# A change to a kernel

A Trainium2 kernel in raw Bass for eight cores. Each change is traced through the code before it is run; then its result is given, and at the end why.

## The reference

~~~python
import jax, jax.numpy as jnp
from jax import lax
import numpy as np
D_MODEL = 2048
BATCH = 2
SEQ = 8192
DEPTH = 2
N_MIXERS = 2
CONV_WIDTH = 3
CHUNK = 128
SG_GROUPS = 8
SG_WIDTH = D_MODEL
D_FF = 5632
RMS_EPS = 1e-5
N_A = (DEPTH + 1) // 2
N_B = DEPTH // 2
kernel_name = "hybrid_shortconv_spatialgate_convffn"
def rmsnorm(x, g):
    xf = x.astype(jnp.float32)
    inv = lax.rsqrt(jnp.mean(xf * xf, axis=-1, keepdims=True) + RMS_EPS)
    return (xf * inv).astype(x.dtype) * g
def causal_dwconv3(x, w):
    s = x.shape[1]
    xp = jnp.pad(x, ((0, 0), (CONV_WIDTH - 1, 0), (0, 0)))
    return xp[:, :s] * w[0] + xp[:, 1:s + 1] * w[1] + xp[:, 2:s + 2] * w[2]
def short_conv_mixer(h, w_in, w_conv, w_out):
    bcx = jnp.einsum('bsd,de->bse', h, w_in)
    gb, gc, xs = jnp.split(bcx, 3, axis=-1)
    y = gb * causal_dwconv3(gc * xs, w_conv)
    return jnp.einsum('bsd,de->bse', y, w_out)
def spatial_gating_mixer(h, w_in, v_norm, w_s, b_s, w_out):
    bsz, s, _ = h.shape
    z = jax.nn.gelu(jnp.einsum('bsd,de->bse', h, w_in))
    u, v = jnp.split(z, 2, axis=-1)
    v = rmsnorm(v, v_norm)
    n_chunks = s // CHUNK
    vr = v.reshape(bsz, n_chunks, CHUNK, SG_GROUPS, SG_WIDTH // SG_GROUPS)
    mask = jnp.tril(jnp.ones((CHUNK, CHUNK), dtype=w_s.dtype))
    ws = w_s * mask
    mixed = jnp.einsum('hts,bnshc->bnthc', ws, vr) + b_s.T[None, None, :, :, None]
    gate = mixed.reshape(bsz, s, SG_WIDTH)
    return jnp.einsum('bsd,de->bse', u * gate, w_out)
def conv_ffn(h, w_up, conv_w, conv_b, w_down):
    up = jnp.einsum('bsd,df->bsf', h, w_up)
    up = causal_dwconv3(up, conv_w) + conv_b
    g, a = jnp.split(up, 2, axis=-1)
    return jnp.einsum('bsf,fd->bsd', jax.nn.silu(g) * a, w_down)
def setup_inputs(seed: int = 0) -> dict:
    key = jax.random.key(seed)
    ks = jax.random.split(key, 20)
    f32 = jnp.float32
    D = D_MODEL
    def nrm(k, shape, scale):
        return jax.random.normal(k, shape, f32) * scale
    def gain(k, shape):
        return 1.0 + 0.02 * jax.random.normal(k, shape, f32)
    return {
        "x": nrm(ks[0], (BATCH, SEQ, D), 1.0),
        "a_norm": gain(ks[1], (N_A, D)),
        "a_in": nrm(ks[2], (N_A, D, 3 * D), D ** -0.5),
        "a_conv": nrm(ks[3], (N_A, CONV_WIDTH, D), CONV_WIDTH ** -0.5),
        "a_out": nrm(ks[4], (N_A, D, D), D ** -0.5),
        "b_norm": gain(ks[5], (N_B, D)),
        "b_in": nrm(ks[6], (N_B, D, 2 * SG_WIDTH), D ** -0.5),
        "b_vnorm": gain(ks[7], (N_B, SG_WIDTH)),
        "b_ws": nrm(ks[8], (N_B, SG_GROUPS, CHUNK, CHUNK), CHUNK ** -0.5),
        "b_bs": gain(ks[9], (N_B, SG_GROUPS, CHUNK)),
        "b_out": nrm(ks[10], (N_B, SG_WIDTH, D), SG_WIDTH ** -0.5),
        "f_norm": gain(ks[11], (DEPTH, D)),
        "f_up": nrm(ks[12], (DEPTH, D, 2 * D_FF), D ** -0.5),
        "f_conv_w": nrm(ks[13], (DEPTH, CONV_WIDTH, 2 * D_FF), CONV_WIDTH ** -0.5),
        "f_conv_b": nrm(ks[14], (DEPTH, 2 * D_FF), 0.01),
        "f_down": nrm(ks[15], (DEPTH, D_FF, D), D_FF ** -0.5),
        "final_norm": gain(ks[16], (D,)),
    }
def reference(x, a_norm, a_in, a_conv, a_out, b_norm, b_in, b_vnorm, b_ws, b_bs, b_out,
              f_norm, f_up, f_conv_w, f_conv_b, f_down, final_norm):
    for i in range(DEPTH):
        j = i // N_MIXERS
        if i % N_MIXERS == 0:
            h = rmsnorm(x, a_norm[j])
            x = x + short_conv_mixer(h, a_in[j], a_conv[j], a_out[j])
        else:
            h = rmsnorm(x, b_norm[j])
            x = x + spatial_gating_mixer(h, b_in[j], b_vnorm[j], b_ws[j], b_bs[j], b_out[j])
        h = rmsnorm(x, f_norm[i])
        x = x + conv_ffn(h, f_up[i], f_conv_w[i], f_conv_b[i], f_down[i])
    return rmsnorm(x, final_norm)
~~~

## The kernel

This version passes the check below. Parts that the changes do not touch are left out, as marked.

~~~python
from collections import deque
from contextlib import ExitStack
import numpy as np
import concourse.bass as bass
import concourse.mybir as mybir
from concourse.bass_utils import run_bass_kernel_spmd
F32 = mybir.dt.float32
BF16 = mybir.dt.bfloat16
AF = mybir.ActivationFunctionType
ALU = mybir.AluOpType
D = 2048
DFF = 5632
NCH = 16
NFC = 44
NQ = 22
# ... lines 16 to 23 left out
N = 344
NN = 342
# ... lines 26 to 29 left out
G_A, G_F0, G_B, G_F1, G_FIN, VN = 0, 16, 32, 48, 64, 80
# ... lines 31 to 35 left out
class Sched:
# ... lines 37 to 44 left out
    def need(self, eng, tok):
# ... lines 46 to 48 left out
        if self.waited[eng].get(sem, 0) >= val:
            return
        self.waited[eng][sem] = val
        self.streams[eng].append(("wait", sem, val))
    def op(self, eng, fn, reads=(), writes=(), dma=False):
        best = {}
        for k in reads:
            t = self.last_w.get(k)
            if t is not None and best.get(t[0], (0, 0))[1] < t[1]:
                best[t[0]] = t
        for k in writes:
            t = self.last_w.get(k)
            if t is not None and best.get(t[0], (0, 0))[1] < t[1]:
                best[t[0]] = t
            for t in self.readers.get(k, {}).values():
                if best.get(t[0], (0, 0))[1] < t[1]:
                    best[t[0]] = t
        if dma:
            i = self.dma_next[eng]
            self.dma_next[eng] = i + 1 if i + 1 < NSP[eng][1] else NSP[eng][0]
            if self.dma_val[i]:
                t = (f"d{i}", self.dma_val[i], "dma")
                if best.get(t[0], (0, 0))[1] < t[1]:
                    best[t[0]] = t
        for t in best.values():
            self.need(eng, t)
        if not dma:
            self.cnt[eng] += 1
            tok = ("e_" + eng, self.cnt[eng], eng)
            inc = 1
        else:
            self.dma_val[i] += 16
            tok = (f"d{i}", self.dma_val[i], "dma")
            inc = 16
        self.streams[eng].append(("op", fn, tok[0], inc))
        for k in writes:
            self.last_w[k] = tok
            self.readers[k] = {}
        for k in reads:
            self.readers.setdefault(k, {})[tok[0]] = tok
        return tok
class Mem:
    def __init__(self, nc, S):
        self.nc, self.S, self.live, self.n = nc, S, [], 0
    def new(self, name, off, cols, dt, gran):
        return Buf(self, name, off, cols, dt, gran)
class Buf:
    def __init__(self, M, name, off, cols, dt, gran):
# ... lines 97 to 103 left out
        S = M.S
# ... lines 105 to 129 left out
        M.live = keep + [self]
    def __getitem__(self, ix):
        return self.t[ix]
    def k(self, c0, c1):
        return [(self.id, i) for i in range(c0 // self.gran, (c1 - 1) // self.gran + 1)]
def build_program():
    nc = bass.Bass("TRN2", target_bir_lowering=False)
    S = Sched()
    M = Mem(nc, S)
    es = ExitStack()
    def dram(name, shape, kind="ExternalInput", dt=F32):
        return nc.dram_tensor(name, shape, dt, kind=kind).ap()
    xh = dram("xh", [128, NCH, L])
    xa = dram("xa", [128, NCH * L])
    cst_d = dram("cst", [128, NCST])
    bsb_d = dram("bsb", [128, 1024])
    wst_d = dram("wst", [128, 1024])
    wmask_d = dram("wmask", [128, 1024])
    a_in_d = dram("a_in", [16, 128, 6144])
    a_out_d = dram("a_out", [8, 128, 4096])
    f_up_d = dram("f_up", [2 * NQ * 2, 128, 4096])
    f_dn_d = dram("f_dn", [2 * NCH, 128, 5632])
    b_u_d = dram("b_u", [8, 128, 4096])
    b_v_d = dram("b_v", [8, 128, 4096])
    b_o_d = dram("b_o", [8, 128, 4096])
    out_d = dram("out", [128, NCH, TOK], kind="ExternalOutput")
# ... lines 156 to 161 stand in the diff
    ps = es.enter_context(nc.psum_tensor("ps", [128, 4096], F32))
    rr = {"bank": 0}
    def nbank():
        b = rr["bank"]
        rr["bank"] = (b + 1) % 8
        return b
    def pk(b):
# ... lines 169 to 174 left out
    R = M.new("R", 3936, 2056, F32, 2)
    A0 = 12160
    ones16 = M.new("onesb", A0 + 129344, 128, BF16, 128)
    S.op("sp", lambda e: e.dma_start(out=cst[:, :], in_=cst_d), writes=cst.k(0, NCST), dma=True)
    S.op("dve", lambda e: e.memset(ones32[:, :], 1.0), writes=ones32.k(0, 128))
    S.op("dve", lambda e: e.memset(ones16[:, :], 1.0), writes=ones16.k(0, 128))
    S.op("dve", lambda e: e.memset(epsb[:, :], EPS), writes=epsb.k(0, 1))
    CK = cst.k(0, 1)
    def cc(col):
        return cst[:, col:col + 1]
    def mm(bank, n, pairs, reads, start=True, stop=True, col0=0):
# ... lines 186 to 193 left out
    def load(buf, c0, c1, src, reads=(), eng="sp", view=None):
        o = buf[:, c0:c1] if view is None else view
        S.op(eng, lambda e: e.dma_start(out=o, in_=src), reads=list(reads), writes=buf.k(c0, c1), dma=True)
    def store(dst, buf, c0, c1, writes, view=None, eng="sp"):
        i = buf[:, c0:c1] if view is None else view
        S.op(eng, lambda e: e.dma_start(out=dst, in_=i), reads=buf.k(c0, c1), writes=list(writes), dma=True)
    def cast(dst, src, key):
        S.op("pool", lambda e: e.dma_start(out=dst, in_=src), writes=[key], dma=True)
    def act(out, in_, func, reads, writes, **kw):
        S.op("act", lambda e: e.activation(out=out, in_=in_, func=func, **kw), reads=reads, writes=writes)
    def tt(eng, out, a, b, op, reads, writes):
        S.op(eng, lambda e: e.tensor_tensor(out=out, in0=a, in1=b, op=op), reads=reads, writes=writes)
    def stt(out, a, scalar, b, op0, op1, reads, writes):
        S.op("dve", lambda e: e.scalar_tensor_tensor(out=out, in0=a, scalar=scalar, in1=b, op0=op0, op1=op1),
             reads=reads, writes=writes)
    def rstd_of(bank, n, t0):
        act(R[:, t0:t0 + n], bk(bank, 0, n), AF.Sqrt, [pk(bank)] + epsb.k(0, 1), R.k(t0, t0 + n),
            scale=1.0 / D, bias=epsb[:, 0:1])
        S.op("dve", lambda e: e.reciprocal(out=R[:, t0:t0 + n], in_=R[:, t0:t0 + n]),
             reads=R.k(t0, t0 + n), writes=R.k(t0, t0 + n))
# ... lines 214 to 257 left out
    def a_xload(w, eng="sp"):
        t0, t1 = AX[w]
# ... lines 260 to 267 left out
        load(s, 0, 6144, a_in_d[j], eng="pool")
# ... lines 269 to 271 left out
    def a_norm(w):
        t0, t1 = AX[w]
# ... lines 274 to 280 left out
        def sqb(g):
# ... lines 282 to 284 left out
            for c in range(4 * g, 4 * g + 4):
                r = st[c]
                S.op("pe", lambda e, r=r, c=c: e.matmul(bk(b, 0, n), ones16[:, :], r[:, 0:n], start=(c == 0), stop=(c == NCH - 1)),
                     reads=r.k(0, n) + ones16.k(0, 128), writes=[pk(b)])
# ... lines 289 to 301 left out
    bg = deque()
    def ahead(loads, works, depth):
        def first():
            for f in loads[:depth]:
                f()
# ... lines 307 to 311 left out
    def pump(n):
        while n > 0 and bg:
            bg.popleft()()
            n -= 1
    ytile = {}
    def a_unit(j, w, each=None, fine=False):
        t0, n = AWIN[w]
        n2 = n + 2
        c0 = t0 - 2
        p, wi = w // 2, w % 2
        if (p, j) not in ytile:
            ytile[p, j] = M.new("y", Y0 + p * YT + j * YS, 2 * n, BF16, n)
        bks = [nbank() for _ in range(3)]
        bgb, bgc, bxs = bks
        s = wload[j]
        hr = [k for c in range(NCH) for k in hAk(c, c0, c0 + n2)]
        if fine:
            for kk in range(NCH):
                for part, b in enumerate(bks):
                    S.op("pe", lambda e, part=part, b=b, kk=kk: e.matmul(
                        bk(b, 0, n2), s[:, (part * 16 + kk) * 128:(part * 16 + kk + 1) * 128], hA[:, kk * L + c0:kk * L + c0 + n2],
                        start=(kk == 0), stop=(kk == NCH - 1)), reads=s.k(0, 1) + hAk(kk, c0, c0 + n2), writes=[pk(b)])
        else:
            for part in (2, 1, 0):
                b = bks[part]
# ... lines 337 to 343 stand in the diff
        tt("dve", t2[:, 0:n2], bk(bgc, 0, n2), t1[:, 0:n2], ALU.mult, [pk(bgc)] + tk[0], tk[1])
        act(t3[:, 0:n], t2[:, 2:n2], AF.Identity, tk[1] + CK, tk[2], scale=cc(AC + j * 3 + 2))
        for tap in (1, 0):
            stt(t3[:, 0:n], t2[:, tap:tap + n], cc(AC + j * 3 + tap), t3[:, 0:n], ALU.mult, ALU.add, tk[1] + tk[2] + CK, tk[2])
        yb = ytile[p, j]
        o = wi * n
        tt("dve", yb[:, o:o + n], bk(bgb, 2, n2), t3[:, 0:n], ALU.mult, [pk(bgb)] + tk[2], yb.k(o, o + n))
# ... lines 351 to 359 left out
    a_unit(0, 0, fine=True)
# ... lines 361 to 363 left out
    a_unit(1, 0)
    for f in sqs[2:] + hs:
        f()
    todo = deque()
    def each(k):
        for _ in range(k):
            if todo:
                todo.popleft()()
    for w in range(1, 6):
        a_xload(w + 2) if w + 2 < 6 else None
        if w + 1 < 6:
# ... lines 375 to 381 stand in the diff
    PZ = A0 + 77056
    wo = []
    def wo_place(i):
        wo.append(M.new("wo", PZ + (2 - i) * 8192, 4096, BF16, 4096))
        load(wo[i], 0, 4096, wo_d[i], reads=[("wo", i)], eng="act")
    for j in range(3, NCH):
        if j == NCH - 1:
            wo_place(0)
            wo_place(1)
        for w in range(6):
            a_unit(j, w)
        if j + 3 < NCH:
# ... lines 394 to 403 stand in the diff
        def blk(b, kk):
            return hp[:, (b * 8 + kk) * N:(b * 8 + kk + 1) * N]
        def bkey(b, kk):
            return hp.k((b * 8 + kk) * N, (b * 8 + kk + 1) * N)
        hv = hp[:, 0:56 * N].rearrange("p (b k n) -> p b k n", k=8, n=N)
        got = {}
        def fetch(kk):
            for c in (kk, kk + 8):
# ... lines 412 to 436 stand in the diff
        a, b = tiles[T]
        n = b - a
        cs = [2 * cp + ci for cp in cps for ci in range(2)]
        pend = {}
        rr["bank"] = (rr["bank"] + 1) // 2 * 2 % 8
        same = wins[0][1] == wins[1][1]
        xd = len(xb) - 2
        def xload(c):
            q = ring("xb", xb)
            load(q, 0, n, xs_d[si][:, c, a:b], reads=xkeys(si, c, a, b))
            pend[c] = q
        for i in range(xd):
            xload(cs[i])
        for i, c in enumerate(cs):
            if i % 2 == 0:
                s, done = get_w(c // 2)
            if i + xd < NCH:
                xload(cs[i + xd])
# ... lines 455 to 457 left out
            for (w0, wn, rd, rk) in wins:
                bb = nbank()
                bbs.append(bb)
                mm(bb, wn, [(s[:, (ci * 16 + kk) * 128:(ci * 16 + kk + 1) * 128], rd(kk)) for kk in range(NCH)],
                   s.k(0, 1) + [k for kk in range(NCH) for k in rk(kk)])
            if i == 0:
                while late:
                    late.pop(0)()
            if same:
# ... lines 467 to 469 left out
                tt("dve", xv, xv, ps[:, bb * 512:bb * 512 + 1024].rearrange("p (b c) -> p b c", c=512)[:, :, 0:wn], ALU.add,
                   xc.k(0, n) + [pk(bb), pk(bb + 1)], xc.k(0, n))
            for (w0, wn, rd, rk), bb in [] if same else zip(wins, bbs):
                o = w0 - a
                tt("dve", xc[:, o:o + wn], xc[:, o:o + wn], bk(bb, 0, wn), ALU.add, xc.k(0, n) + [pk(bb)], xc.k(0, n))
            stat_add(i == 0, xc[:, 0:n], xc.k(0, n), n, sq, acc)
            store(xs_d[si + 1][:, c, a:b], xc, 0, n, [("x", si + 1, T, c)], eng="act")
            if i % 2 == 1:
                done()
# ... lines 479 to 501 stand in the diff
    fup = {}
    def fup_h(p):
        fup["h", p] = M.new("h", A0 + p * 38528, 56 * N, BF16, N)
# ... lines 505 to 513 stand in the diff
        o = ZT + 16512
        fup["S"] = {}
        for i, nm in enumerate(("s1", "s4", "s5", "c21", "c12", "X")):
            fup["S"][nm] = M.new(nm, o + i * 1376, N, F32, N)
        fup["mo"] = [M.new("mo", o + 8256 + i * 2752, 4 * NN, BF16, 2 * NN) for i in range(2)]
    def wcomb(slot, stg, w):
        def b(i):
            return slot[:, i * w:(i + 1) * w]
        def kk(i):
            return slot.k(i * w, (i + 1) * w)
        b12, k12 = stg[:, 0:w], stg.k(0, w)
        b21, k21 = stg[:, w:2 * w], stg.k(w, 2 * w)
        todo = []
        for o, u, uk, v, vk, op in ((4, b21, k21, b(0), kk(0), ALU.subtract), (2, b(0), kk(0), b(1), kk(1), ALU.add), (6, b21, k21, b(1), kk(1), ALU.add),
# ... lines 528 to 538 stand in the diff
        def __init__(self, l, n, q, ty, p):
            self.l, self.n, self.q, self.ty, self.p = l, n, q, ty, p
            self.slot, self.hp = fup["wA"][(2 * q + ty) % 2], fup["h", p]
            b0 = 4 * (n % 2)
            self.bA, self.bB, self.bC, self.bD = b0, b0 + 1, b0 + 2, b0 + 3
            i = q % 11
            self.j = 22 * (q // 11) + i
            if ty == 0:
                self.T = fup["Tg"][2 * p:2 * p + 2]
            else:
                k = fmul["s"] = (fmul["s"] + 1) % 2
                self.T = fup["Ta"][2 * k:2 * k + 2]
        def prod(self, bank, wb, hb, start):
            slot, hp = self.slot, self.hp
            mm(bank, N, [(slot[:, wb * 1024 + kk * 128:wb * 1024 + (kk + 1) * 128], hp[:, (hb * 8 + kk) * N:(hb * 8 + kk + 1) * N]) for kk in range(8)],
               slot.k(wb * 1024, wb * 1024 + 1024) + hp.k(hb * 8 * N, (hb + 1) * 8 * N), start, True)
        def copy(self, nm, bank):
            q = fup["S"][nm]
            act(q[:, :], bk(bank, 0, N), AF.Copy, [pk(bank)], q.k(0, N))
        def comb(self, o, a, b, op):
            o, a, b = [fup["S"][i] for i in (o, a, b)]
            tt("pool", o[:, :], a[:, :], b[:, :], op, a.k(0, N) + b.k(0, N), o.k(0, N))
# ... lines 561 to 563 left out
        def view(self, jj):
            bb = self.bA if jj == 0 else self.bC
            T = self.T[jj]
            return (T, T[:, 0:684].rearrange("p (b c) -> p b c", c=NN), self.j + 11 * jj + NFC * self.ty,
                    ps[:, bb * 512:bb * 512 + 1024].rearrange("p (b c) -> p b c", c=512), [pk(bb), pk(bb + 1)])
        def tap(self, jj):
            T, Tv, ch, v, k = self.view(jj)
            act(Tv, v[:, :, 2:N], AF.Identity, k + CK, T.k(0, 1), scale=cc(FW[self.l] + ch * 3 + 2), bias=cc(FB[self.l] + ch))
        def taps(self, jj):
            T, Tv, ch, v, k = self.view(jj)
            for t in (1, 0):
                stt(Tv, v[:, :, t:t + NN], cc(FW[self.l] + ch * 3 + t), Tv, ALU.mult, ALU.add, k + T.k(0, 1) + CK, T.k(0, 1))
        def silu(self, jj):
            if self.ty == 0:
                T = self.T[jj]
                act(T[:, 0:684], T[:, 0:684], AF.Silu, T.k(0, 1), T.k(0, 1))
    def up_mult(s):
        mo = fup["mo"][fmul["n"] % 2]
        fmul["n"] += 1
        for jj in range(2):
            Tg, Ta = fup["Tg"][2 * s.p + jj], s.T[jj]
            tt("pool", mo[:, jj * 684:(jj + 1) * 684], Tg[:, 0:684], Ta[:, 0:684], ALU.mult, Tg.k(0, 1) + Ta.k(0, 684), mo.k(jj * 684, (jj + 1) * 684))
        for jj in range(2):
            j = s.j + 11 * jj
            store(mq_d[s.p][:, j, :], mo, jj * 684, (jj + 1) * 684, [("m", s.p, j)])
    def f_up(l, hook, casts):
# ... lines 590 to 596 stand in the diff
                sets += [(q, ty, p) for ty in range(2) for p in range(3)]
        left = {}
        for (q, ty, p) in sets:
            left[2 * q + ty] = left.get(2 * q + ty, 0) + 1
        loaded = 2
        todo = deque()
        prev = prev2 = None
        for idx, (q, ty, p) in enumerate(sets):
            u = 2 * q + ty
            s = Set(l, idx, q, ty, p)
            s.prod(s.bB, 4, 3, True)
            s.copy("s4", s.bB)
            if prev:
                prev.into(prev.bD, "X")
            s.prod(s.bA, 2, 4, True)
            if prev:
                prev.tap(1)
            s.copy("s1", s.bA)
# ... lines 615 to 620 stand in the diff
            while late:
                rr["bank"] = 6
                late.pop(0)()
            s.copy("s5", s.bC)
            s.comb("s4", "s4", "s5", ALU.subtract)
# ... lines 626 to 631 stand in the diff
            if prev:
                prev.silu(1)
# ... lines 634 to 649 stand in the diff
                loaded += 1
            if left[u] == 0 and casts:
                cast(*casts.pop(0))
            hook(len(sets) - 1 - idx)
        prev.into(prev.bD, "X")
        prev.tap(1)
        prev.taps(0)
        prev.silu(0)
        if prev2.ty == 1:
# ... lines 659 to 663 left out
    MROW = 2 * NN
    MB = 60192
    WDN = A0 + 120384
    def m_piece(p, h):
        off = A0 + MB * (p % 2) + (38304 if h else 0)
# ... lines 669 to 702 left out
    def f_down(l, si, after, last_x=None):
        xbs = [M.new("xb", A0 + 154176 + i * 2752, 684, F32, 684) for i in range(3)]
        sq = M.new("sq", A0 + 162432, 684, F32, 684)
# ... lines 706 to 718 left out
        for n in range(NS):
# ... lines 720 to 722 left out
            for h in range(2):
                if n == 0 and h == 0:
                    for cut in ((0, 28), (28, 42), (42, 44)):
                        js = order[cut[0]:cut[1]]
                        rk = []
                        for j in js:
                            mb = fdn["m", p, 1 if j >= 28 else 0]
                            rk += mb.k((j - (28 if j >= 28 else 0)) * MROW, (j - (28 if j >= 28 else 0)) * MROW + 1)
                        def fn(e, js=js, w=w, b=b, rows=[m_row(0, j, 0, NN) for j in js]):
                            ins = None
                            for j, r in zip(js, rows):
                                ins = e.matmul(bk(b, 0, NN), w[:, j * 128:(j + 1) * 128], r, start=(j == 0), stop=(j == 43))
                            return ins
                        S.op("pe", fn, reads=rk + w.k(0, 1), writes=[pk(b)])
                else:
                    mm(b + h, NN, [(w[:, j * 128:(j + 1) * 128], m_row(p, j, h * NN, (h + 1) * NN)) for j in range(NFC)], w.k(0, 1) + m_keys(p))
            if n + 1 < NS:
                xload(n + 1)
            while late:
                rr["bank"] = 2 * ((n + 2) % 4)
                late.pop(0)()
            acc = accs[p % 2]
            X = xbuf[n]
            xk = X.k(0, 684)
            xv = X[:, 0:684].rearrange("p (b c) -> p b c", c=NN)
            tt("dve", xv, xv, ps[:, b * 512:b * 512 + 1024].rearrange("p (b c) -> p b c", c=512)[:, :, 0:NN], ALU.add,
               xk + [pk(b), pk(b + 1)], xk)
# ... lines 750 to 755 stand in the diff
            if c == NCH - 1:
                late.append(lambda acc=acc, p=p: (stat_fin(acc, 684, FS[p]), after(p, -1)))
                if p == 2 and last_x is not None:
                    rr["bank"] = 2 * ((n + 2) % 4)
                    late.pop(0)()
            if p < 2 and c == 3:
                for h in range(2):
                    m_piece(p + 1, h)
                    rows = (0, 7, 14, 21, 28) if h == 0 else (28, 36, 44)
                    for r0, r1 in zip(rows, rows[1:]):
# ... lines 766 to 809 stand in the diff
        n = (b - a) // 2
        wins = [(a + wi * n, n, (lambda kk, wi=wi, n=n, T=T: ytile[T, kk][:, wi * n:wi * n + n]),
                 (lambda kk, wi=wi, n=n, T=T: ytile[T, kk].k(wi * n, wi * n + n))) for wi in range(2)]
        proj(T, AT, seq[8 * T:8 * T + 8], wo_get, 0, xb, sq, accs[T % 2], wins, a_after)
    pump(1000)
    bst = {}
    def b_h(T, place, xlb, si=2):
        t0, t1 = BT[T]
        n = t1 - t0
        hb = M.new("hB", place, NCH * 768, BF16, 768)
        bst["h", T] = hb
        got = {}
        def fetch(c):
            b = got[c] = ring("bxl", xlb)
            load(b, 0, n, xs_d[si][:, c, t0:t1], reads=xkeys(si, c, t0, t1))
        def f(c):
            b = got[c]
            for (u0, u1) in ((0, 384), (384, n)):
                stt(hb[:, c * 768 + u0:c * 768 + u1], b[:, u0:u1], cc(G_B + c), R[:, t0 + u0:t0 + u1], ALU.mult, ALU.mult,
                    b.k(0, n) + R.k(t0 + u0, t0 + u1) + CK, hb.k(c * 768, c * 768 + 768))
            if T == 2:
                S.op("dve", lambda e: e.memset(hb[:, c * 768 + n:c * 768 + 768], 0.0), writes=hb.k(c * 768, c * 768 + 768))
        return ahead([lambda c=c: fetch(c) for c in range(NCH)], [lambda c=c: f(c) for c in range(NCH)], len(xlb))
    def b_first():
        wb = [M.new("wb", A0 + 87680 + i * 8192, 4096, BF16, 4096) for i in range(3)]
        order = []
        for T in range(3):
            order += list(range(24))
        st = {"n": 0}
        def wnext():
# ... lines 840 to 844 left out
            load(s, 0, 4096, wb_d[order[i]], reads=[("wb", order[i])], eng="act")
# ... lines 846 to 848 left out
    def mixer_b():
        wb, wnext, nxt = bst["w"]
        def take():
            return nxt.pop(0)
        def more():
            s = wnext()
            if s is not None:
                nxt.append(s)
        wsr = [M.new("wsr", ZW + i * 2048, 1024, BF16, 1024) for i in range(6)]
        wsTm = M.new("wsTm", ZW + 12288, 1024, F32, 1024)
        bsb = M.new("bsb", ZW + 16384, 1024, F32, 1024)
        tmps = [M.new("tmp", ZW + 20480 + i * 2048, 512, F32, 512) for i in range(6)]
        accs = [M.new("acc", A0 + 112256, 768, F32, 768)]
        def o_get(cp):
# ... lines 863 to 869 stand in the diff
        vb = M.new("v", A0 + 63104, 6 * 2048, BF16, 256)
        sm = M.new("ss", A0 + 115328, 64, F32, 8)
        rv = M.new("rv", A0 + 132480, 8, F32, 8)
        load(wsTm, 0, 1024, wst_d)
        load(bsb, 0, 1024, bsb_d)
        for hf in range(2):
            load(tmps[hf], 0, 512, wmask_d[:, hf * 512:(hf + 1) * 512])
        for hf in range(2):
            tt("dve", wsTm[:, hf * 512:(hf + 1) * 512], wsTm[:, hf * 512:(hf + 1) * 512], tmps[hf][:, :], ALU.mult,
               wsTm.k(0, 1) + tmps[hf].k(0, 1), wsTm.k(0, 1))
        for T in range(3):
            t0, t1 = BT[T]
            nt = t1 - t0
            hb = bst["h", T]
            nfull = nt // 128
            tail = nt % 128
            nchunk = nfull + (1 if tail else 0)
# ... lines 887 to 898 stand in the diff
                fup_x()
                bg.extend(h_build(fup_h(0), 0, 3, G_F1, fup["xl"], True))
            bst["ug"] = ug
            hk = [k for c in range(NCH) for k in hb.k(c * 768, c * 768 + 768)]
            for q in range(8):
                s = take()
                for ci in range(nchunk):
                    b = nbank()
                    mm(b, 256, [(hb[:, kk * 768 + ci * 128:kk * 768 + ci * 128 + 128], s[:, kk * 256:(kk + 1) * 256]) for kk in range(NCH)],
                       s.k(0, 1) + hk)
                    while late:
                        late.pop(0)()
                    t = ring("btmp", tmps)
                    act(t[:, 0:256], bk(b, 0, 256), AF.Gelu_apprx_tanh, [pk(b)], t.k(0, 1))
                    S.op("act", lambda e, t=t, ci=ci, q=q: e.activation(out=t[:, 256:512], in_=t[:, 0:256], func=AF.Square,
                                                                        accum_out=sm[:, ci * 8 + q:ci * 8 + q + 1]),
                         reads=t.k(0, 1), writes=t.k(0, 1) + sm.k(ci * 8, ci * 8 + 8))
                    o = ci * 2048 + q * 256
                    S.op("dve", lambda e, o=o, t=t: e.tensor_copy(out=vb[:, o:o + 256], in_=t[:, 0:256]), reads=t.k(0, 1), writes=vb.k(o, o + 256))
                more()
                pump(1)
            sv = sm[:, 0:8 * nchunk].rearrange("p (c q) -> p c q", q=8)
            S.op("dve", lambda e, sv=sv, nchunk=nchunk: e.tensor_reduce(out=rv[:, 0:nchunk], in_=sv, axis=mybir.AxisListType.X, op=ALU.add),
                 reads=sm.k(0, 8 * nchunk), writes=rv.k(0, 1))
            act(rv[:, 0:nchunk], rv[:, 0:nchunk], AF.Sqrt, rv.k(0, 1) + epsb.k(0, 1), rv.k(0, 1), scale=1.0 / D, bias=epsb[:, 0:1])
            S.op("dve", lambda e, nchunk=nchunk: e.reciprocal(out=rv[:, 0:nchunk], in_=rv[:, 0:nchunk]), reads=rv.k(0, 1), writes=rv.k(0, 1))
            for ci in range(nchunk):
                S.op("dve", lambda e, ci=ci: e.tensor_scalar(out=wsr[ci][:, :], in0=wsTm[:, :], scalar1=rv[:, ci:ci + 1], scalar2=None, op0=ALU.mult),
                     reads=rv.k(0, 1) + wsTm.k(0, 1), writes=wsr[ci].k(0, 1))
            def gates(it):
# ... lines 929 to 948 left out
                if wt:
                    stt(t2[:, nf:nf + wt], bk(b, nf, nf + wt), cc(VN + j), bsb[:, jg * 128:jg * 128 + wt], ALU.mult, ALU.add,
                        [pk(b)] + CK + bsb.k(0, 1), t2.k(0, 1))
                o = j * UW + c0
                tt("dve", ug[:, o:o + n], t1[:, 0:n], t2[:, 0:n], ALU.mult, t1.k(0, 1) + t2.k(0, 1), ug.k(o, o + n))
            gl = deque()
            for jg in range(8):
                s = take()
                for ji in range(2):
                    j = 2 * jg + ji
                    for wi, cis in enumerate(bw):
# ... lines 960 to 964 left out
                        mm(bu, n, [(s[:, (ji * 16 + kk) * 128:(ji * 16 + kk + 1) * 128], hb[:, kk * 768 + c0:kk * 768 + c0 + n]) for kk in range(NCH)],
                           s.k(0, 1) + hk)
                        gl.append((j, jg, wi, cis, nf, wt, n, c0, bu))
                        if len(gl) > (2 if jg == 0 else 1):
                            gates(gl.popleft())
                more()
                pump(1)
            while gl:
# ... lines 973 to 985 stand in the diff
                c0 = 128 * cis[0]
                wins.append((t0 + c0, n, (lambda kk, c0=c0, n=n, ug=ug, UW=UW: ug[:, kk * UW + c0:kk * UW + c0 + n]),
                             (lambda kk, c0=c0, n=n, ug=ug, UW=UW: ug.k(kk * UW + c0, kk * UW + c0 + n))))
            proj(T, BT, range(8), o_get, 2, xb, sq, accs[T % 2], wins, b_after)
        pump(1000)
    for l in range(2):
# ... lines 992 to 998 stand in the diff
        casts = [(wdn_d[l * NCH + c], f_dn_d[l * NCH + c], ("dn", l, c)) for c in range(NCH)]
        if l == 0:
            casts += [(wb_d[8 * i + q], d[q], ("wb", 8 * i + q)) for i, d in enumerate((b_v_d, b_u_d, b_o_d)) for q in range(8)]
        f_up(l, hook, casts)
        assert not casts
        if l == 0:
            def after(p, c):
                if p == 1 and c == -1:
                    bg.extend(b_h(0, A0 + 175968, [M.new("xl", A0 + 167936 + i * 3072, 768, F32, 768) for i in range(2)]))
                if p == 2 and c == 8:
                    b_first()
                pump(1)
            f_down(0, 1, after)
            pump(1000)
            mixer_b()
        else:
            fxl = [M.new("xl", A0 + 175968 + i * 2752, 688, F32, 688) for i in range(6)]
            def fin_ops(T):
                s = FS[T]
                def f(c):
                    def g():
                        b = ring("fxl", fxl)
                        load(b, 0, 684, xs_d[4][:, c, s:s + 684], reads=xkeys(4, c, s, s + 684))
                        stt(b[:, 0:684], b[:, 0:684], cc(G_FIN + c), R[:, s:s + 684], ALU.mult, ALU.mult,
                            b.k(0, 684) + R.k(s, s + 684) + CK, b.k(0, 684))
                        store(out_d[:, c, s - 4:s + 680], b, 0, 684, [("out", T, c)])
                    return g
                return [f(c) for c in range(NCH)]
            lastx = {}
            def last_x(c):
                lastx[c] = M.new("xz", A0 + MB + c * 2752, 684, F32, 684)
                return lastx[c]
            def after(p, c):
                if c == -1 and p < 2:
                    bg.extend(fin_ops(p))
                pump(1)
            f_down(1, 3, after, last_x)
# ... lines 1036 to 1045 stand in the diff
        def make(engname):
            def body(e):
                for item in S.streams[engname]:
                    if item[0] == "wait":
                        e.wait_ge(sems[item[1]], item[2])
                    else:
                        ins = item[1](e)
                        ins.then_inc(sems[item[2]], item[3])
                if engname == "sp":
                    for i in range(NDS):
                        if S.dma_val[i]:
                            e.wait_ge(sems[f"d{i}"], S.dma_val[i])
# ... lines 1058 to 1137 left out
        t0 = 0 if qi == 0 else 2
# ... lines 1139 to 1141 left out
~~~

## The check

Each version is built for the chip and then run in the instruction-level simulator with its race detector on. The run must end, and the outputs must be finite and agree with the reference within bounds. A version can fail by a data race, a semaphore race, a deadlock, NaN or inf, wrong values, a read of memory that it has not written, or a refusal by the build. The simulator fills memory that was never written with NaN and refuses most reads of bytes that still belong to an earlier tile.

## Change 1, to the kernel above

~~~diff
--- before.py
+++ after.py
@@ -156,6 +156,7 @@
     xs_d = [xh] + [dram(f"xs{i}", [128, NCH, L], kind="Internal") for i in range(1, 5)]
     wo_d = dram("wo16", [8, 128, 4096], kind="Internal", dt=BF16)
     wdn_d = dram("wdn16", [2 * NCH, 128, 5632], kind="Internal", dt=BF16)
+    wu_d = dram("wu16", [4, 128, 4096], kind="Internal", dt=BF16)
     wb_d = dram("wb16", [24, 128, 4096], kind="Internal", dt=BF16)
     mq_d = [dram(f"mq{p}", [128, NFC, 2 * NN], kind="Internal", dt=BF16) for p in range(3)]
     sems = {n: es.enter_context(nc.semaphore(n)) for n in ["e_" + e for e in ENGS] + [f"d{i}" for i in range(NDS)]}
@@ -337,7 +338,7 @@
                 mm(b, n2, [(s[:, (part * 16 + kk) * 128:(part * 16 + kk + 1) * 128], hA[:, kk * L + c0:kk * L + c0 + n2]) for kk in range(NCH)],
                    s.k(0, 1) + hr)
                 if each:
-                    each(2 if part == 2 else 1)
+                    each(2 if part else 1)
         t1, t2, t3 = [ring("tmp", tmps) for _ in range(3)]
         tk = [t.k(0, 1) for t in (t1, t2, t3)]
         act(t1[:, 0:n2], bk(bxs, 0, n2), AF.Copy, [pk(bxs)], tk[0])
@@ -375,7 +376,9 @@
             sqs, hs = a_norm(w + 1)
             todo.extend(sqs + hs)
         for j, v in ([(0, 1), (1, 1), (2, 0), (2, 1)] if w == 1 else [(j, w) for j in range(3)]):
-            a_unit(j, v, each)
+            a_unit(j, v, each, fine=(j, v) == (0, 1))
+            if (j, v) == (0, 1):
+                each(4)
             if w == 5:
                 load_wa(j + 3)
         each(99)
@@ -394,10 +397,12 @@
             load_wa(j + 3)
         if j < 11:
             cast(wo_d[j - 3], a_out_d[j - 3], ("wo", j - 3))
+        elif j < 15:
+            cast(wu_d[j - 11], f_up_d[(j - 11) // 2 * 2 * NQ + (j - 11) % 2], ("wu", j - 11))
     def pairs(buf, o):
         t = buf[:, o:o + N]
         return bass.AP(tensor=t.tensor, offset=t.offset, ap=[list(t.ap[0]), [NN, 2], [1, N]])
-    def h_build(hp, p, si, gcol, xlb, zero, engs="ddddd"):
+    def h_build(hp, p, si, gcol, xlb, zero, engs="ddddd", fine=False):
         s = FS[p]
         t0, t1 = s - 2, s + 2 * NN
         n = t1 - t0
@@ -412,25 +417,42 @@
                 b = got[c] = ring("xl", xlb)
                 z0 = 2 if zero else 0
                 load(b, z0, n, xs_d[si][:, c, t0 + z0:t1], reads=xkeys(si, c, t0 + z0, t1))
+        def mul(kk, c, w0):
+            b = got[c]
+            if zero:
+                for w in range(2):
+                    o, ok = blk(w0 + w, kk), bkey(w0 + w, kk)
+                    z = 2 if w == 0 else 0
+                    stt(o[:, z:N], b[:, w * NN + z:w * NN + N], cc(gcol + c), R[:, t0 + w * NN + z:t0 + w * NN + N], ALU.mult, ALU.mult,
+                        b.k(0, n) + R.k(t0 + w * NN + z, t0 + w * NN + N) + CK, ok)
+                    if z:
+                        S.op("dve", lambda e, o=o: e.memset(o[:, 0:2], 0.0), writes=ok)
+            else:
+                stt(hv[:, w0:w0 + 2, kk, :], pairs(b, 0), cc(gcol + c), pairs(R, t0), ALU.mult, ALU.mult,
+                    b.k(0, n) + R.k(t0, t0 + NN + N) + CK, bkey(w0, kk) + bkey(w0 + 1, kk))
+        def sums(kk):
+            for i, (o, u, v, op) in enumerate(((4, 0, 3, ALU.add), (6, 0, 2, ALU.add), (5, 1, 3, ALU.add),
+                                               (2, 2, 3, ALU.subtract), (1, 1, 0, ALU.subtract))):
+                tt({"d": "dve", "p": "pool"}[engs[i]], blk(o, kk), blk(u, kk), blk(v, kk), op, bkey(u, kk) + bkey(v, kk), bkey(o, kk))
         def step(kk):
             def f():
-                for c, w0 in ((kk, 0), (kk + 8, 2)):
-                    b = got[c]
-                    if zero:
-                        for w in range(2):
-                            o, ok = blk(w0 + w, kk), bkey(w0 + w, kk)
-                            z = 2 if w == 0 else 0
-                            stt(o[:, z:N], b[:, w * NN + z:w * NN + N], cc(gcol + c), R[:, t0 + w * NN + z:t0 + w * NN + N], ALU.mult, ALU.mult,
-                                b.k(0, n) + R.k(t0 + w * NN + z, t0 + w * NN + N) + CK, ok)
-                            if z:
-                                S.op("dve", lambda e, o=o: e.memset(o[:, 0:2], 0.0), writes=ok)
-                    else:
-                        stt(hv[:, w0:w0 + 2, kk, :], pairs(b, 0), cc(gcol + c), pairs(R, t0), ALU.mult, ALU.mult,
-                            b.k(0, n) + R.k(t0, t0 + NN + N) + CK, bkey(w0, kk) + bkey(w0 + 1, kk))
-                for i, (o, u, v, op) in enumerate(((4, 0, 3, ALU.add), (6, 0, 2, ALU.add), (5, 1, 3, ALU.add),
-                                                   (2, 2, 3, ALU.subtract), (1, 1, 0, ALU.subtract))):
-                    tt({"d": "dve", "p": "pool"}[engs[i]], blk(o, kk), blk(u, kk), blk(v, kk), op, bkey(u, kk) + bkey(v, kk), bkey(o, kk))
+                mul(kk, kk, 0)
+                mul(kk, kk + 8, 2)
+                sums(kk)
             return f
+        if fine:
+            works = []
+            for kk in range(8):
+                works += [lambda kk=kk: mul(kk, kk, 0), lambda kk=kk: mul(kk, kk + 8, 2), lambda kk=kk: sums(kk)]
+            d = len(xlb) // 2
+            def first():
+                for kk in range(d):
+                    fetch(kk)
+            def more(i):
+                works[i]()
+                if i % 3 == 1 and i // 3 + d < 8:
+                    fetch(i // 3 + d)
+            return [first] + [lambda i=i: more(i) for i in range(24)]
         return ahead([lambda kk=kk: fetch(kk) for kk in range(8)], [step(kk) for kk in range(8)], len(xlb) // 2)
     late = []
     def proj(T, tiles, cps, get_w, si, xb, sq, acc, wins, after_c):
@@ -479,23 +501,6 @@
             if i == NCH - 1:
                 late.append(lambda: (stat_fin(acc, n, a), after_c(T, -1)))
             after_c(T, i)
-    def ring_plan(seq, nslots):
-        held = [None] * nslots
-        used = [-1] * nslots
-        slot, issue = [], {}
-        for i, x in enumerate(seq):
-            if x in held:
-                q = held.index(x)
-            else:
-                def far(q):
-                    nx = [k for k in range(i, len(seq)) if seq[k] == held[q]]
-                    return (nx[0] if nx else len(seq), -used[q])
-                q = max(range(nslots), key=far)
-                issue.setdefault(used[q], []).append((x, q))
-                held[q] = x
-            used[q] = i
-            slot.append(q)
-        return slot, issue
     ZF = A0 + 115584
     ZW = A0 + 134880
     ZT = A0 + 167648
@@ -505,9 +510,11 @@
         return fup["h", p]
     def fup_x():
         fup["xl"] = [M.new("xl", ZF + o, 688, F32, 688) for o in (0, 2752, 5504, 8256)]
-    def fup_w():
-        fup["wA"] = [M.new("wA", ZW + i * 14336, 7168, BF16, 1024) for i in range(2)]
-        fup["wB"] = M.new("wB", ZW + 28672, 2048, BF16, 1024)
+    fup["wA"] = [None, None]
+    def fup_w(i):
+        fup["wA"][i] = M.new("wA", ZW + i * 14336, 7168, BF16, 1024)
+        if i == 1:
+            fup["wB"] = M.new("wB", ZW + 28672, 2048, BF16, 1024)
     def fup_t():
         fup["Ta"] = [M.new("Ta", ZF + 11008 + i * 2752, 684, F32, 684) for i in range(3)] + [M.new("Ta", ZT + 30272, 684, F32, 684)]
         fup["Tg"] = [M.new("Tg", ZT + i * 2752, 688, F32, 688) for i in range(6)]
@@ -528,11 +535,15 @@
                                     (5, b12, k12, b(1), kk(1), ALU.subtract), (3, b(0), kk(0), b12, k12, ALU.add)):
             todo.append(lambda eng="dve", o=o, u=u, uk=uk, v=v, vk=vk, op=op: tt(eng, b(o), u, v, op, uk + vk, kk(o)))
         return todo
-    def up_load(l, u):
-        slot, stg = fup["wA"][u % 2], fup["wB"]
-        src = f_up_d[l * 2 * NQ + u]
-        load(slot, 0, 2048, src[:, 0:2048], eng="pool")
-        load(stg, 0, 2048, src[:, 2048:4096], eng="pool")
+    def up_load(l, u, stg=None):
+        slot = fup["wA"][u % 2]
+        stg = stg or fup["wB"]
+        if u < 2:
+            src, eng, rk = wu_d[2 * l + u], "sp", [("wu", 2 * l + u)]
+        else:
+            src, eng, rk = f_up_d[l * 2 * NQ + u], "pool", []
+        load(slot, 0, 2048, src[:, 0:2048], reads=rk, eng=eng)
+        load(stg, 0, 2048, src[:, 2048:4096], reads=rk, eng=eng)
         return wcomb(slot, stg, 1024)
     fmul = {"n": 0, "s": 0}
     class Set:
@@ -590,7 +601,7 @@
         sets = []
         for q in range(NQ):
             if q == 0:
-                sets += [(q, ty, p) for p in range(3) for ty in range(2)]
+                sets += [(q, ty, p) for ps_ in ((0, 1), (2,)) for ty in range(2) for p in ps_]
             elif q == NQ - 1:
                 sets += [(q, 0, 0), (q, 0, 1), (q, 1, 0), (q, 1, 1), (q, 0, 2), (q, 1, 2)]
             else:
@@ -615,6 +626,7 @@
             if prev:
                 prev.taps(0)
                 prev.silu(0)
+            pump(0 if late else 1)
             if prev2 and prev2.ty == 1:
                 up_mult(prev2)
             s.prod(s.bC, 1, 6, True)
@@ -626,6 +638,7 @@
             s.comb("X", "s1", "s4", ALU.add)
             if prev:
                 prev.taps(1)
+            pump(0 if late else 1)
             s.prod(s.bB, 0, 5, False)
             s.copy("c21", s.bB)
             s.comb("X", "X", "c21", ALU.subtract)
@@ -634,16 +647,19 @@
             full = idx + 1 < len(sets) and 2 * sets[idx + 1][0] + sets[idx + 1][1] == loaded - 1
             for _ in range(len(todo) if full else min(2, len(todo))):
                 todo.popleft()()
+            pump(0 if late else 1)
             s.prod(s.bA, 6, 2, False)
             s.into(s.bA, "s4")
+            pump(0 if late else 1)
             s.prod(s.bC, 5, 0, False)
             s.copy("c12", s.bC)
             s.comb("X", "X", "c12", ALU.add)
             s.tap(0)
+            pump(0 if late else 1)
             s.prod(s.bD, 3, 1, True)
             prev2, prev = prev, s
             left[u] -= 1
-            pump(2)
+            pump(2 if idx == 0 else 1)
             if left[u] == 0 and loaded < 2 * NQ:
                 assert not todo
                 todo.extend([lambda: None] * 2 + up_load(l, loaded))
@@ -750,6 +766,8 @@
             if n + 3 < NS:
                 dn_load(l, n + 3)
             stat_add(c == 0, X[:, 0:684], xk, 684, sq, acc)
+            if last_x is not None and p == 2 and c < 6:
+                act(X[:, 0:684], X[:, 0:684], AF.Copy, xk + CK, xk, scale=cc(G_FIN + c))
             if not (last_x is not None and p == 2):
                 o = FST[p] - FS[p]
                 store(xs_d[si + 1][:, c, FST[p]:FS[p] + 684], X, 0, 684, [("x", si + 1, p, c)], view=X[:, o:684])
@@ -766,44 +784,36 @@
                         m_load(p + 1, h, r0, r1)
             after(p, c)
     wo_place(2)
+    for i in range(4):
+        wo.append(M.new("wo", A0 + 38528 + i * 8192, 4096, BF16, 4096))
     xb = [M.new("xb", PZ + 24576 + i * 2752, 688, F32, 688) for i in range(4)]
     accs = [M.new("acc", o, 688, F32, 688) for o in (PZ + 24576 + 11008, A0 + 197856)]
-    sqA = M.new("sq", A0 + 38528, 688, F32, 688)
+    sqA = M.new("sq", A0 + 71296, 688, F32, 688)
     seq = [cp if T != 1 else 7 - cp for T in range(3) for cp in range(8)]
-    wslot, wissue = ring_plan(seq, 3)
+    wslot = [0, 1, 2, 3, 4, 5, 6, 0] + [0, 6, 5, 4, 3, 2, 1, 0] + [0, 1, 2, 0, 1, 2, 0, 1]
+    wissue = {0: (3, 3), 1: (4, 4), 2: (5, 5), 3: (6, 6), 4: (7, 0), 8: (0, 0), 16: (3, 0), 17: (4, 1), 18: (5, 2), 19: (6, 0), 20: (7, 1)}
     wpos = {"i": 0}
     def wo_issue(i):
-        for cp, q in wissue.get(i, ()):
+        if i in wissue:
+            cp, q = wissue[i]
             load(wo[q], 0, 4096, wo_d[cp], reads=[("wo", cp)], eng="act")
     def wo_get(cp):
         i = wpos["i"]
         wpos["i"] += 1
         assert seq[i] == cp
         return wo[wslot[i]], lambda: wo_issue(i)
-    assert wissue[-1] == [(0, 0), (1, 1), (2, 2)]
     fup_x()
+    def units(l, u, stg=None):
+        cs = []
+        return [lambda: cs.extend(up_load(l, u, stg))] + [lambda: cs.pop(0)()] * 5
     def a_after(T, i):
         if i == -1 and T < 2:
-            steps = h_build(fup_h(T), T, 1, G_F0, fup["xl"], False)
-            if T == 1:
-                fup_w()
-                steps = with_units(0, steps)
-            bg.extend(steps)
-        if i == -1 or i % 2 == 1:
+            s = h_build(fup_h(T), T, 1, G_F0, fup["xl"], False, "ddddd" if T == 0 else "dddpp")
+            fup_w(T)
+            w = units(0, T, M.new("wB", A0 + 129600, 2048, BF16, 1024) if T == 0 else None)
+            bg.extend([s[0], w[0], s[1], s[2], s[3], w[1], s[4], w[2], s[5], w[3], s[6], w[4], s[7], w[5], s[8]])
+        if i >= 0:
             pump(1)
-        if T == 2 and i % 4 != 1:
-            pump(1)
-    def with_units(l, steps):
-        cs = [[], []]
-        def issue(u):
-            cs[u].extend(up_load(l, u))
-        todo = [steps[0], lambda: issue(0)]
-        for i, f in enumerate(steps[1:]):
-            todo.append(f)
-            todo += [lambda: cs[0].pop(0)()] if i < 5 else [lambda: cs[1].pop(0)()]
-            if i == 4:
-                todo.append(lambda: issue(1))
-        return todo + [lambda: cs[1].pop(0)()] * 2
     for T in range(3):
         a, b = AT[T]
         sq = sqA if T < 2 else M.new("sq", ZT, 688, F32, 688)
@@ -863,7 +873,7 @@
             return take(), more
         def b_after(T, i):
             pump(1)
-            if T == 2 and i % 4 != 1:
+            if T == 2 and i % 3 == 2:
                 pump(1)
         xl2 = [M.new("xl", ZF + i * 3072, 768, F32, 768) for i in range(3)]
         sq = M.new("sq", ZF + 13792, 768, F32, 768)
@@ -887,12 +897,14 @@
             bw = [list(range(0, 3)), list(range(3, nfull))]
             if T == 0:
                 UW = 772
-                ug = M.new("ug", A0, NCH * UW, BF16, 4)
-                bg.extend(b_h(1, A0 + 24704, xl2))
+                ug = M.new("ug", A0 + 38400, NCH * UW, BF16, 4)
+                bg.extend(b_h(1, A0 + 13824, xl2))
             elif T == 1:
                 UW = 644
                 ug = M.new("ug", ZT, NCH * UW, BF16, 4)
                 accs.append(M.new("acc", ZT + 20608, 640, F32, 640))
+                bg.extend(b_h(2, A0 + 38528, xl2))
+                pump(1)
             else:
                 ug = bst["ug"]
                 pump(1000)
@@ -973,13 +985,14 @@
                 gates(gl.popleft())
             if T == 0:
                 xb = [M.new("xb", A0 + 190848 + i * 3072, 768, F32, 768) for i in range(3)]
-            if T == 1:
-                bg.extend(b_h(2, A0 + 38528, xl2))
-                pump(1)
             if T == 2:
                 pump(1000)
-                fup_w()
-                bg.extend(with_units(1, h_build(fup_h(1), 1, 3, G_F1, fup["xl"], False)))
+                fup_w(0)
+                fup_w(1)
+                s = h_build(fup_h(1), 1, 3, G_F1, fup["xl"], False, "dddpp")
+                w, v = units(1, 0), units(1, 1)
+                bg.extend([s[0], w[0], s[1], s[2]] + w[1:3] + [s[3]] + w[3:5] + [s[4], w[5], v[0]] + s[5:] + v[1:])
+                pump(2)
             wins = []
             for wi, cis in enumerate(bw):
                 n = 128 * len(cis) + (tail if wi == 1 else 0)
@@ -992,7 +1005,7 @@
         si = 1 if l == 0 else 3
         gcol = G_F0 if l == 0 else G_F1
         fup_t()
-        bg.extend(h_build(fup_h(2), 2, si, gcol, fup["xl"] + fup["Tg"][4:6], False, "dppdp"))
+        bg.extend(h_build(fup_h(2), 2, si, gcol, fup["xl"] + fup["Tg"][4:6], False, "dddpp", True))
         pump(1)
         def hook(left, l=l):
             f_tail(l, left)
@@ -1036,10 +1049,13 @@
             pump(1000)
             s = FS[2]
             o = FST[2] - s
-            for c in range(NCH):
+            for c in (6, 0, 7, 8, 1, 9, 10, 2, 11, 12, 3, 13, 4, 14, 5, 15):
                 X = lastx[c]
-                stt(X[:, 0:684], X[:, 0:684], cc(G_FIN + c), R[:, s:s + 684], ALU.mult, ALU.mult,
-                    X.k(0, 684) + R.k(s, s + 684) + CK, X.k(0, 684))
+                if c < 6:
+                    tt("pool", X[:, 0:684], X[:, 0:684], R[:, s:s + 684], ALU.mult, X.k(0, 684) + R.k(s, s + 684), X.k(0, 684))
+                else:
+                    stt(X[:, 0:684], X[:, 0:684], cc(G_FIN + c), R[:, s:s + 684], ALU.mult, ALU.mult,
+                        X.k(0, 684) + R.k(s, s + 684) + CK, X.k(0, 684))
                 store(out_d[:, c, FST[2] - 4:TOK], X, 0, 684, [("out", 2, c)], view=X[:, o:684])
     eng_attr = {"pe": "tensor", "act": "scalar", "dve": "vector", "pool": "gpsimd", "sp": "sync"}
     with nc.Block() as block:
~~~

### Trace

1. Hunks in order.
- `wu_d`: four new DRAM bf16 slabs.
- `a_unit`: `each` counts become 2, 2, 1. Unit (0,1) becomes `fine`, followed by `each(4)`.
- Casts at j = 11..14 fill `wu_d`.
- `h_build` is split into `mul` and `sums`, with a `fine` form of 25 items.
- `ring_plan` is removed. `fup_w(i)` allocates one weight slot at a time.
- `up_load` takes u < 2 from `wu_d` on sp.
- `f_up` reorders q=0 and gains pumps.
- `f_down` scales X on act for c < 6 of the last tile.
- `wo` gets seven slots with hand-written tables, `sqA` moves, and `a_after` interleaves.
- `mixer_b`: `ug` and `hB` move, and tile 2's h is built earlier.
- The final norm gets a new order and pool multiplies.

2. Does `wu` hold the right slabs before it is read? j=11,12,13,14 give source indices 0, 1, 44, 45, with destinations 0..3. `up_load` reads `wu_d[2 * l + u]` under `("wu", 2*l+u)`: l=0 gives 0, 1 and l=1 gives 2, 3. The writer key is the reader key, and DRAM slab and slot are bf16 after the pool cast. The sp loads therefore do not cast. A cast needs SWDGE by the Trainium skill's DMA page, and `cast` stays on pool.

3. Fine unit (0,1). Each of 16 kk issues three matmuls into three banks, `start` at kk=0 and `stop` at 15, reading `hAk(kk, ...)`. The bank keys order them against the readers. The statistics bank of `a_norm` accumulates across popped items. Four items are popped by the end of unit (0,1), as before, and then five per unit instead of four. The bank is finished no later than before, so three banks per unit do not wrap onto it any sooner. The body of `a_norm` is partly left out.

4. The `wo` tables by hand. Slots 0, 1, 2 start with cp 0, 1, 2. In T=0, after i=0..3, cp 3..6 go to slots 3..6. After i=4, cp 7 goes to slot 0, last read at i=0. T=1 reads cp 7..0 from 0,6,5,4,3,2,1,0. Slot 0 is read for cp 7 at i=8, then reloaded with cp 0, which is read at i=15. T=2 reads slots 0, 1, 2 holding cp 0, 1, 2. After 16: cp3→0, 17: cp4→1, 18: cp5→2, 19: cp6→0, 20: cp7→1. Each replaced slot has just been read, and each read finds its cp.

5. Bytes of the new `wo` slots: A0+38528 to A0+71296, `sqA` to 74048, `PZ` at 77056. `fup_h(0)` ends at 38528. Is `fup_h(1)` (38528..77056) placed on a slot still needed? It is created in `a_after(1,-1)`, run from `late` in T=2's first step, when every T=1 matmul and `stat_add` is emitted. T=2 uses slots 0..2 and a `sq` at ZT. No later use exists.

6. Early weight slot in T=1. Staging `wB` occupies A0+129600..133696, starting where `ones16` ends (129344+256). `wA[0]` occupies 134880..149216. The y tiles of T=0 have been read. Could y of T=1 reach below 149216? `Y0` and `YT` are left out. A tile's y is about 16·1376 = 22016 bytes. If the three tiles end just under the second acc at 197856, T=1 starts near 153800, clear of the slot. The printed lines show no overlap, though they do not pin it down.

7. Queue order in T=1. `bg` receives 15 items: s[0..8] and w[0..5]. Sixteen pumps follow, and the same holds in T=2, then `pump(1000)`. `wcomb` makes five closures, popped by five items. For T=1's unit `stg` is None, so `fup["wB"]` is used, set by `fup_w(1)` just before. Both units are finished before `f_up`.

8. `fine` `h_build`: six buffers, d=3. `first` fetches kk=0,1,2, taking all six. Item i=1 has multiplied both halves of kk=0, then fetches kk=3 into those two. Middle: i=10 fetches kk=6. i=13 fetches kk=7, and i=16 fetches nothing. No buffer is replaced before its multiply is emitted. The `dddpp` sums overwrite blocks 2 and 1 on pool after DVE reads them, and the block keys supply the waits.

9. Is h(2) complete before a set reads it? Dependencies follow emission, so a late item would let matmuls read old bytes. Set order is now (0,0), (0,1), (1,0), (1,1) in (ty,p), then p=2 at idx 4. Pumps: one before `f_up`. Set 0 gives 0 (late pending), 1, 1, 1, 1, then 2, so 6. Sets 1, 2, 3 give 6 each. The total is 1+24 = 25, exactly the 25 items, all emitted before set 4's first `prod`. If late were empty there would be one more pump. The last two fetch buffers are `Tg[4:6]`, used by p=2 only, so their `tap` comes afterward too.

10. Does a `mul` read R of tile 2 before `stat_fin`? The pump before `f_up` runs only fetches. Set 0's first pump is `pump(0 if late else 1)`, and `while late` runs before the next. For layer 1, `b_after(2,-1)` pumps twice, but after `stat_fin`. R is written first.

11. Set reorder against Ta/Tg. The u=0 slot is free at idx 4 and u=1 at idx 5, as before. `up_mult` of (1,p0) at idx 2 is emitted at idx 4, while `Tg[0:2]` is rewritten at idx 6. For idx 5 it is emitted at 7, before `Tg[4:6]` is rewritten at 8. Ta alternates between two pairs, with the same spacing as later q.

12. `mixer_b` bytes. `hB(1)` occupies 13824..38400 (24576 bytes), `ug` 38400..63104 (24704), `vb` begins at 63104. `hB(2)` at 38528..63104 is created at the start of T=1, after T=0's `proj` has emitted all reads of `ug`. Its R columns (BT[2]) came from `f_down`. `stat_fin` of T=0 and T=1 write other columns. `hB(1)`'s 17 items fit T=0's 33 pumps. In T=2, h(0) ends at 38528, under `hB(2)`. The `wA` slots replace `wsr`, `tmps` and the others only after the last `gates`. `v[0]` reloads `wB` after w[5], the last comb that reads it.

13. Last tile. `stat_add` reads raw X, then act writes X·gain through `xk`, giving the right statistics. Copy computes func(scale·in+bias) with a [128,1] scale, which the Trainium skill's ScalarE activation page allows as a pointer operand. Its Copy-specific handling is not described. Then pool multiplies by R, all in SBUF, legal for GpSimd. c ≥ 6 keeps `stt`. The list of c contains 0..15 once each, so no gain is applied twice or missed.

14. Nothing followed leads to a failure. The riskiest new access is set 4's matmul on h(2), closed by the count of 25 pumps before it. What remains open is the y placement behind `wA[0]`, and the builder's view of a pointer scale on Copy. The forecast is a pass.

Verdict before the run: it passes the check (chance of passing: 85 in 100).

### Result

The version passed the check. It also gave the right result on a Trainium2 chip.

## Why change 1 passed

A near version gave wrong values:

~~~text
output 0 (2, 8192, 2048): relative error 4.166e-02 (under 2e-2 is asked for); farthest at (0, 1655, 225): 1.3535597324371338 for 0.9452213048934937
~~~

From that version to this one:

~~~diff
--- before.py
+++ after.py
@@ -627,5 +627,5 @@
                 prev.taps(0)
                 prev.silu(0)
-            pump(1)
+            pump(0 if late else 1)
             if prev2 and prev2.ty == 1:
                 up_mult(prev2)
@@ -639,5 +639,5 @@
             if prev:
                 prev.taps(1)
-            pump(1)
+            pump(0 if late else 1)
             s.prod(s.bB, 0, 5, False)
             s.copy("c21", s.bB)
@@ -648,17 +648,17 @@
             for _ in range(len(todo) if full else min(2, len(todo))):
                 todo.popleft()()
-            pump(1)
+            pump(0 if late else 1)
             s.prod(s.bA, 6, 2, False)
             s.into(s.bA, "s4")
-            pump(1)
+            pump(0 if late else 1)
             s.prod(s.bC, 5, 0, False)
             s.copy("c12", s.bC)
             s.comb("X", "X", "c12", ALU.add)
             s.tap(0)
-            pump(1)
+            pump(0 if late else 1)
             s.prod(s.bD, 3, 1, True)
             prev2, prev = prev, s
             left[u] -= 1
-            pump(1)
+            pump(2 if idx == 0 else 1)
             if left[u] == 0 and loaded < 2 * NQ:
                 assert not todo
~~~

The easiest place to break was the first pump in set 0 of `f_up`. Waits here come from emission order: `op` orders a read only behind writes already emitted. When `f_up` starts, `late` still holds the last projection's `lambda: (stat_fin(acc, n, a), after_c(T, -1))`. The fine `h_build` has already run its fetch item, so the next item is `mul(0, 0, 0)`, which reads `R` for tile 2.

The line `pump(0 if late else 1)` holds it back until `while late:` has emitted the statistics. The rule comes from the code.

The near version had `pump(1)` there. One multiply, for channel chunk 0 (128 channels), then took the older `R`, and the later write of `R` merely waited for that read. Nothing was racing, so only the values were wrong: 4.166e-02 against 2e-2. Row 1655 likely lies in the third tile.

The other four changed pumps stand after `while late:`, where they give 1 in both versions. `pump(2 if idx == 0 else 1)` returns the skipped item. In layer 0, 1 + 4·6 = 25 pumps match 25 items before set 4, the first to read that h. Layer 1 adds two through `b_after`. Without the extra pump, layer 0 would have 24, and the last `sums` would come after set 4's first `prod` (not run).

The trace in hindsight. The forecast was right. Step 10 decided it: it asks whether a `mul` reads `R` before `stat_fin` and closes on the guarded pump, exactly what the near version lacked. Step 9 supplies the count of 25, which holds for layer 0; the two further pumps of layer 1 are named in step 10. One detail of step 11 is inexact: the `Ta` pairs do not have "the same spacing as later q". The pairs of idx 2 and 3 are taken again at idx 5 and 9, three and six sets on, while later q reuse a pair after as few as two sets. The spacing is wider there, so the conclusion stands. Step 6 rested on a guess for `Y0` and `YT`, step 3 on a partly left-out `a_norm`, and step 10 on an unprinted `stat_fin`. The result settles the doubts of step 14 for this build: the y tiles did no harm, and the builder, simulator and chip accepted the pointer scale on Copy.

To carry over. When queued work is moved ahead in a builder that derives waits from emission order, check that each popped item is emitted after the deferred writer of what it reads, here `stat_fin` for `R`. Then recount the pumps against the first consumer.
